# A change to a kernel

A Trainium2 kernel in Tile. Each change is traced through the code before it is run; then its result is given, and at the end why.

## The inputs

From the reference program:

~~~python
D_MODEL = 1024
BATCH = 1
SEQ = 512
DEPTH = 2
CTX_LEN = 256
GRID_W = 64
EXPAND = 2
D_INNER = EXPAND * D_MODEL
HG_KEY_DIM = 128
HG_HEADS = D_INNER // HG_KEY_DIM
HG_VAL_DIM = D_INNER // HG_HEADS
HG_CHUNK = 64
RG_BLOCK = 256
RG_HEADS = D_INNER // RG_BLOCK
RG_CONV_W = 4
RG_C = 8.0
N_HG = (DEPTH + 1) // 2
N_RG = DEPTH // 2
EPS = 1e-6
kernel_name = 'hybrid_hgrn2_rglru_prefix_dit'
F32 = jnp.float32
_drawn_inputs = setup_inputs
def setup_inputs(seed: int = 0) -> dict:
    key = jax.random.key(seed)
    ks = jax.random.split(key, 24)
    n = jax.random.normal
    D, E = D_MODEL, D_INNER
    u = jax.random.uniform(ks[21], (N_RG, 2, E), minval=0.9, maxval=0.999)
    s = u ** (1.0 / RG_C)
    return {
        'x': n(ks[0], (BATCH, SEQ, D), F32),
        'c': n(ks[1], (BATCH, D), F32),
        'ctx': n(ks[2], (BATCH, CTX_LEN, D), F32),
        'c_ctx': n(ks[3], (D,), F32),
        'ada_w': n(ks[4], (DEPTH, D, 3 * D), F32) * (0.5 * D ** -0.5),
        'ada_b': n(ks[5], (DEPTH, 3 * D), F32) * 0.02,
        'norm_g': 1.0 + 0.02 * n(ks[6], (DEPTH, D), F32),
        'final_norm_g': 1.0 + 0.02 * n(ks[7], (D,), F32),
        'hg_w_in': n(ks[8], (N_HG, D, 5 * E), F32) * D ** -0.5,
        'hg_lower_bounds': n(ks[9], (DEPTH + 1, E), F32) * 0.5,
        'hg_norm_g': 1.0 + 0.02 * n(ks[10], (N_HG, E), F32),
        'hg_w_out': n(ks[11], (N_HG, E, D), F32) * E ** -0.5,
        'rg_w_in': n(ks[12], (N_RG, D, 2 * E), F32) * D ** -0.5,
        'rg_conv_w': n(ks[13], (N_RG, RG_CONV_W, E), F32) * RG_CONV_W ** -0.5,
        'rg_conv_b': n(ks[14], (N_RG, E), F32) * 0.02,
        'rg_w_a': n(ks[15], (N_RG, 2, RG_HEADS, RG_BLOCK, RG_BLOCK), F32) * RG_BLOCK ** -0.5,
        'rg_b_a': n(ks[16], (N_RG, 2, E), F32) * 0.02,
        'rg_w_x': n(ks[17], (N_RG, 2, RG_HEADS, RG_BLOCK, RG_BLOCK), F32) * RG_BLOCK ** -0.5,
        'rg_b_x': n(ks[18], (N_RG, 2, E), F32) * 0.02,
        'rg_lambda': jnp.log(s) - jnp.log1p(-s),
        'rg_w_out': n(ks[19], (N_RG, E, D), F32) * E ** -0.5,
    }
def setup_inputs(seed=0):
    import zlib
    import numpy as np
    out = dict(_drawn_inputs(seed))
    spreads = {}
    factors = {'norm_g': 4.749,
     'final_norm_g': 8.62,
     'hg_lower_bounds': 8.0,
     'hg_norm_g': 8.0,
     'rg_b_a': 41.837,
     'rg_b_x': 30.854,
     'rg_conv_b': 3.24}
    for name, (base, spread) in spreads.items():
        noise = np.random.default_rng([zlib.crc32(name.encode()), seed]).standard_normal(out[name].shape)
        drawn = base * np.exp(spread * noise) if base else spread * noise
        out[name] = __import__('jax').numpy.asarray(drawn.astype(out[name].dtype))
    for name, factor in factors.items():
        out[name] = (out[name] * factor).astype(out[name].dtype)
    return out
~~~

## The kernel

This version passes the check below.

~~~python
from contextlib import ExitStack
import concourse.bass as bass
import concourse.tile as tile
from concourse import mybir
F32 = mybir.dt.float32
F32R = mybir.dt.float32r
U8 = mybir.dt.uint8
AF = mybir.ActivationFunctionType
ALU = mybir.AluOpType
PSUM = bass.MemoryType.PSUM
P = 128
CTX = 256
LAT = 512
NT = CTX + LAT
HN = NT // 2
ROWS, GW = 8, 64
DK = 8
NH = 16
NC = NT // P
NLEV = 7
NM = 5
RH = 8
EPS = 1e-6
_COLS = {}
_n = 0
for _name, _w in (("c", 16), ("ada_b0", 24), ("ada_b1", 24), ("norm_g", 16), ("final_g", 8), ("hg_lb", 48),
                  ("hg_g", 16), ("conv_w", 64), ("conv_b", 16), ("b_a", 32), ("b_x", 32), ("lam", 32)):
    _COLS[_name] = (_n, _w)
    _n += _w
NPRM = _n
NCST = P + 4
def view(t, off, dims):
    a = t[:]
    if isinstance(a, Nothing):
        return a
    return bass.AP(tensor=a.tensor, offset=a.offset + off, ap=[a.ap[0]] + [list(d) for d in dims])
def perm(ap):
    return ap.rearrange("p (w r) -> p r w", r=ROWS)
def grid(ap):
    return ap.rearrange("p (r w) -> p r w", w=GW)
def phase(main, weight, filler, total):
    interleave(upto(main, weight), weight, filler, total)
def upto(main, weight):
    n = 0.0
    for w in main:
        if w is not None:
            n += w
            yield w
        elif n >= weight:
            return
class Nothing:
    def __call__(self, *a, **k):
        return self
    __getattr__ = __getitem__ = __call__
    def __iter__(self):
        return iter((self, self))
    def __enter__(self):
        return self
    def __exit__(self, *a):
        return False
class Weights:
    def __init__(self, tc, nc, raw, hi, lo, aps, plan, ahead):
        self.tc, self.nc, self.rp, self.hp, self.lp = tc, nc, raw, hi, lo
        self.aps, self.plan, self.ahead = aps, plan, ahead
        self.taken, self.presplit, self.urgent = [], True, 0
        self.nraw = self.nsplit = 0
        self.slots = {}
        self.raws, self.parts = {}, {}
    def load(self, upto):
        while self.nraw < min(upto, len(self.plan)):
            i = self.nraw
            kind, *key = self.plan[i]
            pl, tag, cols = (self.slots if kind == "ada" else {}).get(self.plan[i], (self.rp, "raw", 1024))
            t = pl.tile([P, cols], F32, name=f"raw{i}", tag=tag)[:, :1024]
            src = self.aps[kind]
            for j in key:
                src = src[j]
            self.nc.sync.dma_start(t, src)
            self.raws[i] = t
            self.nraw += 1
    def split(self, upto):
        while self.nsplit < min(upto, len(self.plan)):
            i = self.nsplit
            self.nsplit += 1
            if self.plan[i][0] == "ada":
                continue
            self.load(i + 1)
            hi, lo = [pl.tile([P, cols], F32R, name=f"{n}{i}", tag=tag)[:, :1024] for n, (pl, tag, cols) in
                      zip(("hi", "lo"), self.slots.get(self.plan[i], ((self.hp, "hi", 1024), (self.lp, "lo", 1024))))]
            r = self.raws.pop(i)
            with self.tc.high_priority(self.urgent):
                self.nc.scalar.activation(hi, r, AF.Copy)
                self.nc.vector.tensor_tensor(lo, r, hi.bitcast(F32), ALU.subtract)
            self.parts[i] = (hi, lo)
    def split_to(self, *key):
        if self.plan is not None:
            self.split(self.plan.index(key) + 1)
    def get(self, *key):
        i = len(self.taken)
        self.taken.append(key)
        if self.plan is None:
            return Nothing()
        assert self.plan[i] == key, (self.plan[i], key)
        self.load(i + 1)
        self.split(i + 1)
        self.load(i + self.ahead)
        if self.presplit and i + 1 < len(self.plan) and self.plan[i + 1][0] != "ada":
            self.split(i + 2)
        return (self.raws if key[0] == "ada" else self.parts).pop(i)
def run_all(gen):
    for _ in gen or ():
        pass
def interleave(main, weight, filler, total):
    done, n = 0.0, 0.0
    for w in main:
        n += w
        while filler is not None and done < total * min(1.0, n / weight):
            try:
                done += next(filler)
            except StopIteration:
                filler = None
    run_all(filler)
def build(tc, ins, out, plan):
    nc = tc.nc
    PE, V, A = nc.tensor, nc.vector, nc.scalar
    es = ExitStack()
    pool = lambda name, bufs=1, **k: es.enter_context(tc.tile_pool(name=name, bufs=bufs, **k))
    one = pool("one")
    dps = pool("dps", 4, space=PSUM)
    aps = pool("aps", 4, space=PSUM)
    rawp, hip, lop, blkp = pool("rawp", 3), pool("hip", 3), pool("lop", 3), pool("blkp")
    def dtile(name):
        return dps.tile([P, 512], F32, name=name, tag="d")
    def atile(name):
        return aps.tile([P, 512], F32, name=name, tag="a")
    names = {"ada": "ada", "in": "hgw", "v": "hgv", "out": "hgo", "rin": "rgi", "gate": "rgg", "rout": "rgo"}
    W = Weights(tc, nc, rawp, hip, lop, {k: ins[n] for k, n in names.items()}, plan, 9)
    wget = W.get
    prm = one.tile([P, NPRM], F32, name="prm")
    nc.scalar.dma_start(prm, ins["prm"])
    cst = one.tile([P, NCST], F32, name="cst")
    nc.scalar.dma_start(cst, ins["cst"])
    masks = one.tile([P, NM, 32], U8, name="masks")
    ident, sel, ones_d, ones_v = cst[:, 0:P], cst[:, P:P + 2], cst[:, P + 2:P + 3], cst[:, P + 3:P + 4]
    x1 = one.tile([P, DK, NT], F32, name="x1")
    for k in range(DK):
        nc.sync.dma_start(x1[:, k], ins["x"][:, k])
    ones_r = one.tile([P, P], F32R, name="ones_r")
    A.activation(ones_r, ones_v.to_broadcast([P, P]), AF.Copy)
    def prm_(name, i=0, w=None):
        o, n = _COLS[name]
        return prm[:, o + i:o + i + (n if w is None else w)]
    epst = one.tile([P, 1], F32, name="epst")
    V.memset(epst, EPS)
    h_hi = one.tile([P, DK, NT], F32R, name="h_hi")
    h_lo = one.tile([P, DK, NT], F32R, name="h_lo")
    ada = [one.tile([P, 3, DK, 2], F32, name=f"ada{l}") for l in range(2)]
    amul = one.tile([P, DK, 2], F32, name="amul")
    sc = one.tile([P, DK, 32], F32, name="sc")
    V.memset(sc, 0.0)
    csig = one.tile([P, 16], F32, name="csig")
    A.activation(csig, prm_("c"), AF.Sigmoid)
    V.tensor_tensor(sc[:, :, 0:2], prm_("c").rearrange("p (k n) -> p k n", n=2),
                    csig.rearrange("p (k n) -> p k n", n=2), ALU.mult)
    def ada_block(l, b):
        ps = atile(f"ada{l}_{b}")
        for j in range(4):
            w = wget("ada", l, b, j)
            for k in range(2):
                PE.matmul(ps[32 * j:32 * j + 32, :], lhsT=sc[:, 2 * j + k, :], rhs=w[:, 512 * k:512 * k + 512],
                          start=k == 0, stop=k == 1, tile_position=(0, 32 * j))
            if j < 3:
                yield 480.0
        blk = blkp.tile([P, 512], F32, name=f"blk{l}_{b}", tag="blk")
        A.activation(blk, ps, AF.Copy)
        yield 500.0
        pt = atile(f"adat{l}_{b}")
        for m in range(4):
            PE.matmul(pt[:, 2 * m:2 * m + 2], lhsT=blk[:, P * m:P * m + P], rhs=sel,
                      start=m == 0, stop=m == 3, skip_group_check=True)
        b_ = prm_(f"ada_b{l}").rearrange("p (s d) -> p s d", s=3)
        for m in range(2):
            s, d = (m, 2 * b) if b < 4 else (2, 4 * (b - 4) + 2 * m)
            V.tensor_tensor(ada[l][:, s, d:d + 2, :], pt[:, 4 * m:4 * m + 4].rearrange("p (d n) -> p d n", n=2),
                            b_[:, s, d:d + 2][:, :, None].to_broadcast([P, 2, 2]), ALU.add)
        if b < 4:
            d = slice(2 * b, 2 * b + 2)
            V.scalar_tensor_tensor(amul[:, d], ada[l][:, 1, d], 1.0,
                                   prm_("norm_g", 8 * l + 2 * b, 2)[:, :, None].to_broadcast([P, 2, 2]),
                                   ALU.add, ALU.mult)
        yield 1000.0
    def rstd_of(accs, ones, tag, parts, between=()):
        n = sum(parts)
        pc = atile(f"ms{tag}")
        for i, a in enumerate(accs):
            for c in range(n):
                PE.matmul(pc[:, c:c + 1], lhsT=a[c], rhs=ones, start=c == 0 and i == 0,
                          stop=c == n - 1 and i == len(accs) - 1, skip_group_check=True)
        r = one.tile([P, 8], F32, name=f"r{tag}", tag="rstd")
        A.activation(r[:, :n], pc[:, :n], AF.Sqrt, bias=epst, scale=1.0)
        V.reciprocal(r[:, :n], r[:, :n])
        run_all(between)
        outs, c0 = [], 0
        for m in parts:
            pb = atile(f"rb{tag}_{c0}")
            for i in range(m):
                PE.matmul(pb[:, P * i:P * i + P], lhsT=r[:, c0 + i:c0 + i + 1].to_broadcast([P, P]), rhs=ident,
                          start=i == 0, stop=i == m - 1, skip_group_check=True)
            outs.append(pb[:, :P * m])
            c0 += m
        return outs
    def chunks(a, c):
        return [a[:, i:i + P] for i in range(c.start, c.stop, P)]
    def sumsq(accs, groups, tile_, k, c):
        i = [k in g for g in groups].index(True)
        if k == groups[i][0]:
            A.activation(accs[i][:, c], x1[:, k, c], AF.Square)
        else:
            t = tile_(f"sq{k}_{c.start}")[:, c]
            A.activation(t, x1[:, k, c], AF.Square)
            (nc.gpsimd if i == 0 and len(groups) == 3 else V).tensor_tensor(accs[i][:, c], accs[i][:, c], t, ALU.add)
    THREE = ((0, 1, 2, 3), (4, 5, 6), (7,))
    segs = (slice(0, CTX), slice(CTX, NT))
    lat = segs[1]
    def hchunk(l, k, i, rs, scr):
        c = segs[i]
        sh = ada[l][:, 0, k, 1 - i:2 - i]
        V.scalar_tensor_tensor(scr[:, c], x1[:, k, c], amul[:, k, 1 - i:2 - i], rs, ALU.mult, ALU.mult)
        to, src = (lambda a: a), scr[:, c]
        if l == 0 and i == 1:
            to, src = grid, perm(src)
        A.activation(to(h_hi[:, k, c]), src, AF.Identity, scale=1.0, bias=sh)
        V.scalar_tensor_tensor(to(h_lo[:, k, c]), src, sh, to(h_hi[:, k, c].bitcast(F32)), ALU.add, ALU.subtract)
    def mm3(ps, pairs, first=True, last=True, skip=False):
        n = len(pairs)
        for i, (wh, wl, xh, xl) in enumerate(pairs):
            PE.matmul(ps, lhsT=wh, rhs=xh, start=first and i == 0, stop=False, skip_group_check=skip)
            PE.matmul(ps, lhsT=wh, rhs=xl, start=False, stop=False, skip_group_check=skip)
            PE.matmul(ps, lhsT=wl, rhs=xh, start=False, stop=last and i == n - 1, skip_group_check=skip)
    def hpairs(w, c, ks=range(DK)):
        return [(w[0][:, P * k:P * k + P], w[1][:, P * k:P * k + P], h_hi[:, k, c], h_lo[:, k, c]) for k in ks]
    l0 = ExitStack()
    p0 = lambda name, bufs=1: l0.enter_context(tc.tile_pool(name=name, bufs=bufs))
    qp, kdp, tp, ap_, sp, rp = p0("qp"), p0("kdp"), p0("tp"), p0("ap"), p0("sp"), p0("rp")
    qqp, kkp, gsp, ktp = p0("qqp", 2), p0("kkp", 2), p0("gsp", 2), p0("ktp", 3)
    vp, tmp = p0("vp", 3), p0("tmp", 4)
    halves = (slice(0, HN), slice(HN, NT))
    st = [{} for _ in range(NH)]
    mtmp = tmp.tile([P, HN], F32, name="mtmp", tag="tmp")[:, :32 * NM]
    nc.scalar.dma_start(mtmp, ins["msk"])
    V.tensor_copy(masks, mtmp.rearrange("p (l t) -> p l t", l=NM))
    def tmpt(name):
        return tmp.tile([P, HN], F32, name=name, tag="tmp")
    def in_evac(h, ty, half, ps):
        s = st[h]
        c = halves[half]
        sg = tmpt(f"sg{h}_{ty}_{half}")
        sigmoid = A.activation(sg, ps, AF.Sigmoid)
        if ty == 0:
            V.tensor_tensor(s["q"][:, c], ps, sg, ALU.mult)
        elif ty == 3:
            V.scalar_tensor_tensor(s["gs"][:, c], ps, prm_("hg_g", h, 1), sg, ALU.mult, ALU.mult)
        else:
            f = s["T0"][:, ty - 1, c]
            V.tensor_scalar(f, sg, oml[:, h:h + 1], lbs[:, h:h + 1], ALU.mult, ALU.add)
            V.tensor_scalar(s["KK"][:, ty - 1, c], f, -1.0, 1.0, ALU.mult, ALU.add)
        return sigmoid
    def in_tiles(h, ty):
        s = st[h]
        if ty == 0:
            s["q"] = qp.tile([P, NT], F32, name=f"q{h}", tag="q")
        elif ty == 1:
            s["T0"] = tp.tile([P, 2, NT], F32, name=f"T0_{h}", tag="T0")
            s["KK"] = kkp.tile([P, 2, NT], F32, name=f"KK{h}", tag="KK")
        elif ty == 3:
            s["gs"] = gsp.tile([P, NT], F32, name=f"gs{h}", tag="gs")
    def in_item(h, ty):
        w = wget("in", h, ty)
        in_tiles(h, ty)
        for half, c in enumerate(halves):
            ps = dtile(f"in{h}_{ty}_{half}")[:, :HN]
            mm3(ps, hpairs(w, c, range(4)), last=False)
            yield 1960.0
            mm3(ps, hpairs(w, c, range(4, 8)), first=False)
            in_evac(h, ty, half, ps)
            yield 1960.0
    def v_item(g):
        for u in range(2):
            st[2 * g + u]["V"] = vp.tile([P, NC, P], F32, name=f"V{2 * g + u}", tag="V")
        pss = [dtile(f"v{g}_{b}") for b in range(3)]
        for part in range(2):
            whi, wlo = (w.rearrange("p (k e) -> p k e", k=4) for w in wget("v", g, part))
            for c in range(NC):
                t = slice(P * c, P * c + P)
                ps = pss[c // 2][:, 256 * (c % 2):256 * (c % 2) + 256]
                for k in range(4):
                    kk = 4 * part + k
                    for i, (xh, w) in enumerate(((h_hi, whi), (h_hi, wlo), (h_lo, whi))):
                        PE.matmul(ps, lhsT=xh[:, kk, t], rhs=w[:, k],
                                  start=part == 0 and k == 0 and i == 0 and c % 2 == 0,
                                  stop=part == 1 and k == 3 and i == 2 and c % 2 == 1, skip_group_check=True)
                if part == 1 and c % 2 == 1:
                    b = c // 2
                    src = pss[b].rearrange("p (c e) -> p c e", c=2)
                    for u in range(2):
                        A.activation(st[2 * g + u]["V"][:, 2 * b:2 * b + 2], src[:, :, P * u:P * u + P], AF.Copy)
                yield 1300.0
    def out_item(heads, accs=None, done=None):
        ws = [wget("out", h) for h in heads]
        gate = ada[0][:, 2]
        parts = segs if accs else halves
        for d, i in [(d, i) for i in range(2) for d in range(DK)] if accs else [(d, i) for d in range(DK) for i in range(2)]:
            e = slice(P * d, P * d + P)
            c = parts[i]
            ps = dtile(f"o{heads[0]}_{d}_{i}")[:, :c.stop - c.start]
            mm3(ps, [(w[0][:, e], w[1][:, e], st[h]["r"][0][:, c], st[h]["r"][1][:, c]) for h, w in zip(heads, ws)])
            for j, g in enumerate(segs):
                a, b = max(c.start, g.start), min(c.stop, g.stop)
                if a < b:
                    xs = x1[:, d, a:b]
                    V.scalar_tensor_tensor(xs, ps[:, a - c.start:b - c.start], gate[:, d, 1 - j:2 - j], xs,
                                           ALU.mult, ALU.add)
            if accs:
                sumsq(accs, THREE, lambda n: ktp.tile([P, NT], F32, name=n, tag="kt"), d, c)
                if d == DK - 1:
                    done(i)
            yield 490.0 * len(heads)
    def kgather(KK, kt, B):
        n = NT // (2 * B)
        A.activation(view(kt, 0, [[2 * B, n], [B, 2], [1, B]]), view(KK, 0, [[2 * B, n], [NT + B, 2], [1, B]]), AF.Copy)
    def prep(h):
        s = st[h]
        QQ = s["QQ"] = qqp.tile([P, 2, NT], F32, name=f"QQ{h}", tag="QQ")
        kd = s["kd"] = kdp.tile([P, NT], F32, name=f"kd{h}", tag="kd")
        kt = s["kt"] = ktp.tile([P, NT], F32, name=f"kt{h}_0", tag="kt")
        V.tensor_tensor(kd, s["KK"][:, 0], s["KK"][:, 1], ALU.add)
        kgather(s["KK"], kt, 1)
        V.tensor_tensor(QQ[:, 0], s["q"], s["T0"][:, 1], ALU.mult)
        V.tensor_tensor(QQ[:, 1], s["q"], s["T0"][:, 0], ALU.mult)
    def hgrn(h):
        s = st[h]
        KK, QQ, kt = s["KK"], s["QQ"], s["kt"]
        At = ap_.tile([P, NC, P], F32, name=f"A{h}", tag="A")
        D = tmpt(f"D{h}").rearrange("p (c t) -> p c t", t=64)[:, :, :32]
        ps = atile(f"dg{h}")
        for c in range(NC):
            for g in range(4):
                t = slice(P * c + 32 * g, P * c + 32 * g + 32)
                PE.matmul(ps[32 * g:32 * g + 32, 32 * c:32 * c + 32], lhsT=s["kd"][:, t], rhs=s["q"][:, t],
                          start=c == 0, stop=c == NC - 1, skip_group_check=True, tile_position=(0, 32 * g))
        A.activation(D, ps[:, :32 * NC].rearrange("p (c t) -> p c t", c=NC), AF.Copy)
        yield 1.5
        T = s["T0"]
        for l in range(NLEV):
            B = 1 << l
            n = NT // (2 * B)
            m = NT // B
            ps = atile(f"lv{h}_{l}")
            w = 64 if B == 64 else 32
            for c in range(NC):
                for g in range(P // w):
                    o = P * c + w * g
                    if B < 32:
                        rhs = view(QQ, o, [[2 * B, 16 // B], [NT + B, 2], [1, B]])
                    elif g % 2 == 0:
                        rhs = QQ[:, 1, o + w:o + 2 * w]
                    else:
                        rhs = QQ[:, 0, o - w:o]
                    PE.matmul(ps[w * g:w * g + w, w * c:w * c + w], lhsT=kt[:, o:o + w], rhs=rhs, start=c == 0,
                              stop=c == NC - 1, skip_group_check=True, tile_position=(0, w * g))
            kv = view(KK, 0, [[2 * B, n], [NT + B, 2], [1, B]])
            V.tensor_tensor(kv, kv, view(T, 1, [[2, n], [m - 1, 2], [0, B]]), ALU.mult)
            if l < NLEV - 1:
                kt = ktp.tile([P, NT], F32, name=f"kt{h}_{l + 1}", tag="kt")
                kgather(KK, kt, 2 * B)
            T2 = tp.tile([P, 2, n], F32, name=f"T{l + 1}_{h}", tag=f"T{l + 1}")
            V.tensor_tensor(T2, view(T, 0, [[m, 2], [2, n]]), view(T, 1, [[m, 2], [2, n]]), ALU.mult)
            qv = view(QQ, 0, [[2 * B, n], [NT + B, 2], [1, B]])
            V.tensor_tensor(qv, qv, view(T, m + 1, [[2, n], [-m - 1, 2], [0, B]]), ALU.mult)
            psv = ps[:, :w * NC].rearrange("p (c t) -> p c t", c=NC)
            if B < 32:
                V.copy_predicated(D, masks[:, l][:, None, :].to_broadcast([P, NC, 32]), psv)
            else:
                for g in range(P // w):
                    q = slice(w * g, w * g + w)
                    k = slice(w * (g ^ 1), w * (g ^ 1) + w)
                    A.activation(At[q, :, k], psv[q], AF.Copy)
            if B == 16:
                for g in range(4):
                    q = slice(32 * g, 32 * g + 32)
                    A.activation(At[q, :, q], D[q], AF.Copy)
            T = T2
            yield 4.0 - 0.3 * l
        for dr, cs in ((0, (0, 1, 2)), (1, (0, 1)), (0, (3, 4)), (1, (3, 4, 5))):
            ps = atile(f"kT{h}_{dr}_{cs[0]}")
            for i, c in enumerate(cs):
                PE.matmul(ps[:, P * i:P * i + P], lhsT=KK[:, dr, P * c:P * c + P], rhs=ident, is_transpose=True,
                          start=i == 0, stop=i == len(cs) - 1, skip_group_check=True)
            A.activation(KK[:, dr, P * cs[0]:P * (cs[-1] + 1)], ps[:, :P * len(cs)], AF.Copy)
        yield 2.0
        Vt = s["V"]
        S = sp.tile([P, 2, NC - 1, P], F32, name=f"S{h}", tag="S")
        chain = {0: [0, 1, 2, 3, 4, 5], 1: [1, 0, 5, 4, 3, 2]}
        slot = {(dr, c): i for dr in chain for i, c in enumerate(chain[dr][1:])}
        for part in ((0, 3), (3, 5)):
            for dr in range(2):
                ps = atile(f"U{h}_{dr}_{part[0]}")
                for i in range(part[0], part[1]):
                    c = chain[dr][i]
                    PE.matmul(ps[:, P * (i - part[0]):P * (i - part[0]) + P], lhsT=KK[:, dr, P * c:P * c + P],
                              rhs=Vt[:, c], start=i == part[0], stop=i == part[1] - 1, skip_group_check=True)
                for i in range(part[0], part[1]):
                    u = ps[:, P * (i - part[0]):P * (i - part[0]) + P]
                    if i == 0:
                        A.activation(S[:, dr, 0], u, AF.Copy)
                    else:
                        c = chain[dr][i]
                        V.scalar_tensor_tensor(S[:, dr, i], S[:, dr, i - 1], T[:, dr, c:c + 1], u, ALU.mult, ALU.add)
            yield 1.5
        if h == NH - 2:
            r_ = kkp.tile([P, 2, NT], F32R, name=f"r{h}", tag="KK")
            rhi, rlo = r_[:, 0], r_[:, 1]
        else:
            rhi, rlo = [rp.tile([P, NT], F32R, name=f"r{n}{h}", tag=f"r{n}{h % 2}") for n in ("hi", "lo")]
        s["r"] = (rhi, rlo)
        parts = halves if h < NH - 1 else segs
        pos, sqs = [], []
        for half, c_ in enumerate(parts):
            ps = atile(f"o{h}_{half}")
            cs = range(c_.start // P, c_.stop // P)
            pos.append(ps[:, :P * len(cs)])
            for i, c in enumerate(cs):
                t = slice(P * c, P * c + P)
                po = ps[:, P * i:P * i + P]
                ops = [(Vt[:, c], At[:, c])]
                if c != 0:
                    ops.append((S[:, 0, slot[0, c]], QQ[:, 1, t]))
                if c != 1:
                    ops.append((S[:, 1, slot[1, c]], QQ[:, 0, t]))
                for j, (a, b) in enumerate(ops):
                    PE.matmul(po, lhsT=a, rhs=b, start=i == 0 and j == 0, stop=c == cs[-1] and j == len(ops) - 1,
                              skip_group_check=True)
            sq = tmpt(f"sq{h}_{half}") if h < NH - 1 else ktp.tile([P, NT], F32, name=f"sq{h}_{half}", tag="kt")
            sq = sq[:, :P * len(cs)]
            A.activation(sq, pos[half], AF.Square)
            sqs.append(sq)
            if h < NH - 1:
                if half == 0:
                    shi, slo = [ktp.tile([P, NT], F32R, name=f"s{n}{h}", tag="kt") for n in ("hi", "lo")]
                A.activation(shi[:, c_], sq, AF.Copy)
                V.tensor_tensor(slo[:, c_], sq, shi[:, c_].bitcast(F32), ALU.subtract)
            yield 1.3
        if h < NH - 1:
            for half, c in enumerate(parts):
                pm = atile(f"pm{h}_{half}")[:, :HN]
                PE.matmul(pm, lhsT=ones_r, rhs=shi[:, c], start=True, stop=False)
                PE.matmul(pm, lhsT=ones_r, rhs=slo[:, c], start=False, stop=True)
                A.activation(sqs[half], pm, AF.Sqrt, bias=epst, scale=1.0)
            yield 0.5
        for half, c in enumerate(parts):
            g = s["gs"][:, c]
            if h < NH - 1:
                rs = sqs[half]
                V.reciprocal(rs, rs)
                V.tensor_tensor(rs, rs, pos[half], ALU.mult)
                V.tensor_tensor(rs, rs, g, ALU.mult)
            else:
                rs = g
                V.tensor_tensor(g, g, pos[half], ALU.mult)
                n = c.stop - c.start
                V.tensor_tensor(g, g, rstd_of([chunks(sqs[half], slice(0, n))], ones_v, f"v{half}", (n // P,))[0],
                                ALU.mult)
            if half == 0:
                A.activation(rhi[:, :CTX], rs[:, :CTX], AF.Copy)
                V.tensor_tensor(rlo[:, :CTX], rs[:, :CTX], rhi[:, :CTX].bitcast(F32), ALU.subtract)
            r0, r1 = [max(i - CTX, 0) // GW for i in (c.start, c.stop)]
            if r1:
                src = grid(rs[:, -GW * (r1 - r0):])
                A.activation(perm(rhi[:, CTX:])[:, r0:r1], src, AF.Copy)
                V.tensor_tensor(perm(rlo[:, CTX:])[:, r0:r1], src, perm(rhi[:, CTX:].bitcast(F32))[:, r0:r1],
                                ALU.subtract)
            yield 3.5
    HW = 1.5 + 28.0 - 6.3 + 2.0 + 3.0 + 1.6 + 1.5 + 7.0
    wide = [(qqp, "QQ", 2 * NT), (kkp, "KK", 2 * NT), (sp, "S", 2 * (NC - 1) * P), (qqp, "QQ", 2 * NT),
            (kkp, "KK", 2 * NT), (tp, "T0", 2 * NT)]
    for i in range(16):
        W.slots["ada", 0, i // 4, i % 4] = (rawp, "raw", 1024) if i in (10, 11) else wide[(i if i < 10 else i - 2) % 6]
    W.slots["v", 0, 0] = (wide[2], wide[0])
    acc0 = kdp.tile([P, NT], F32, name="acc0", tag="kd")
    for k in range(DK):
        sumsq([acc0], (range(DK),), lambda n: ktp.tile([P, NT], F32, name=n, tag="kt"), k, slice(0, NT))
    lbt = one.tile([P, 6, 16], F32, name="lbt")
    lbs, oml = lbt[:, 4], lbt[:, 5]
    l3 = prm_("hg_lb").rearrange("p (r h) -> p r h", r=3)
    V.tensor_tensor(lbt[:, 3], l3[:, 0], l3[:, 1], ALU.max)
    V.tensor_tensor(lbt[:, 3], lbt[:, 3], l3[:, 2], ALU.max)
    for r in range(3):
        V.tensor_tensor(lbt[:, r], l3[:, r], lbt[:, 3], ALU.subtract)
    A.activation(lbt[:, 0:3], lbt[:, 0:3], AF.Exp)
    V.tensor_tensor(lbt[:, 3], lbt[:, 0], lbt[:, 1], ALU.add)
    V.tensor_tensor(lbt[:, 3], lbt[:, 3], lbt[:, 2], ALU.add)
    V.reciprocal(lbt[:, 3], lbt[:, 3])
    V.tensor_tensor(lbs, lbt[:, 0], lbt[:, 3], ALU.mult)
    V.tensor_scalar(oml, lbs, -1.0, 1.0, ALU.mult, ALU.add)
    W.presplit = False
    rs0 = qp.tile([P, NT], F32, name="rs0", tag="q")
    block = ada_block(0, 0)
    for _ in range(3):
        next(block)
    pbs = rstd_of([chunks(acc0, slice(0, NT))], ones_d, "h0", (2, 4), block)
    for i, pb in enumerate(pbs):
        A.activation(rs0[:, segs[i]], pb, AF.Copy)
    wi = [wget("in", 0, 0)]
    first = [(ty, half, (dtile if ty < 2 else atile)(f"in0_{ty}_{half}")[:, :HN]) for ty in range(3) for half in range(2)]
    def first_in(k):
        for ty, half, ps in first:
            mm3(ps, hpairs(wi[ty], halves[half], [k]), first=k == 0, last=k == DK - 1)
    for b in range(4):
        for k in (2 * b, 2 * b + 1):
            scr = ktp.tile([P, NT], F32, name=f"scr0_{k}", tag="kt")
            for i, c in enumerate(segs):
                hchunk(0, k, i, rs0[:, c] if k else pbs[i], scr)
            if k == 0:
                wi.append(wget("in", 0, 1))
        if b < 3:
            run_all(ada_block(0, b + 1))
        if b == 0:
            wi.append(wget("in", 0, 2))
        if b == 2:
            W.split_to("v", 0, 0)
        first_in(2 * b)
        first_in(2 * b + 1)
    W.ahead, W.presplit, W.urgent = 3, True, 200
    for ty, half, ps in first:
        if half == 0:
            in_tiles(0, ty)
        evac = in_evac(0, ty, half, ps)
    spt = one.tile([P, 7, 32], F32, name="spt")
    sp8, spm8, spm16 = spt[:, 4], spt[:, 5], spt[:, 6]
    lam = prm_("lam")
    with tc.issue_after(getattr(evac, "ins", evac)):
        A.activation(spt[:, 0], lam, AF.Abs)
    A.activation(spt[:, 0], spt[:, 0], AF.Exp, scale=-1.0)
    V.tensor_scalar(spt[:, 1], spt[:, 0], 2.0, None, ALU.add)
    V.reciprocal(spt[:, 1], spt[:, 1])
    V.tensor_tensor(spt[:, 0], spt[:, 0], spt[:, 1], ALU.mult)
    V.tensor_tensor(spt[:, 1], spt[:, 0], spt[:, 0], ALU.mult)
    V.tensor_scalar(spt[:, 2], spt[:, 1], 2.0 / 17, 2.0 / 15, ALU.mult, ALU.add)
    for n in (13, 11, 9, 7, 5, 3, 1):
        V.tensor_tensor(spt[:, 2], spt[:, 2], spt[:, 1], ALU.mult)
        V.tensor_scalar(spt[:, 2], spt[:, 2], 2.0 / n, None, ALU.add)
    V.tensor_tensor(spt[:, 2], spt[:, 2], spt[:, 0], ALU.mult)
    V.tensor_scalar(spt[:, 3], lam, -1.0, 0.0, ALU.mult, ALU.max)
    V.tensor_tensor(spt[:, 2], spt[:, 2], spt[:, 3], ALU.add)
    V.tensor_scalar(sp8, spt[:, 2], 8.0, None, ALU.mult)
    V.tensor_scalar(spm8, spt[:, 2], -8.0, None, ALU.mult)
    V.tensor_scalar(spm16, spt[:, 2], -16.0, None, ALU.mult)
    prep(0)
    def weave(gen, gens, every):
        side = chain_(gens)
        for i, x in enumerate(gen):
            yield x
            if i % every == every - 1:
                next(side, None)
        run_all(side)
    def chain_(gens):
        for g in gens:
            yield from g
    def head_in(h):
        outs = out_item((h - 3, h - 2)) if h % 2 and h >= 3 else None
        yield from in_item(h, 0)
        yield from in_item(h, 1)
        yield from in_item(h, 2)
        prep(h)
        if h % 2 == 0:
            yield from v_item(h // 2)
        if h < NH - 1:
            yield from outs or ()
            yield from in_item(h, 3)
    def extra(h):
        if h in (1, 2):
            return [ada_block(0, 3 + h)]
        return [ada_block(1, h - 10)] if h >= 10 else []
    for h in range(NH):
        if h == 0:
            fill, total = [v_item(0), in_item(0, 3), weave(head_in(1), extra(1), 3)], 54700.0
        elif h < NH - 1:
            fill, total = [weave(head_in(h + 1), extra(h + 1), 3)], 47000.0 if h < NH - 2 else 23500.0
        else:
            fill, total = [in_item(h, 3), out_item((h - 3, h - 2, h - 1))], 31400.0
        interleave(hgrn(h), HW, chain_(fill), total)
    accs1 = [pl.tile([P, n], F32, name=f"acc1_{i}", tag=t)[:, :NT]
             for i, (pl, t, n) in enumerate(((kdp, "kd", NT), (qp, "q", NT), (sp, "S", 2 * (NC - 1) * P)))]
    rs1 = []
    def norm1(i):
        c = segs[i]
        rs1.extend(rstd_of([chunks(a, c) for a in accs1], ones_d, f"h1_{i}", ((c.stop - c.start) // P,)))
    run_all(out_item((NH - 1,), accs1, norm1))
    W.presplit = False
    wx = [wget("rin", 0, 0, e) for e in range(2)]
    first = [[(w, dtile(f"rc{e}")[:, :CTX]) for e, w in enumerate(wx)]]
    wg = wget("rin", 0, 1, 0)
    first.append([(w, (dtile if e < 2 else atile)(f"rl{e}")) for e, w in enumerate(wx + [wg])])
    scr = [ktp.tile([P, NT], F32, name=f"scr1_{k}", tag="kt") for k in range(2)]
    for i, c in enumerate(segs):
        for k in range(DK):
            hchunk(1, k, i, rs1[i], scr[k % 2])
            for w, ps in first[i]:
                mm3(ps, hpairs(w, c, [k]), first=k == 0, last=k == DK - 1)
    W.presplit = True
    l0.close()
    l1 = ExitStack()
    p1 = lambda name, bufs=1: l1.enter_context(tc.tile_pool(name=name, bufs=bufs))
    xbp, xrp, ggp, yp = p1("xbp", 2), p1("xrp"), p1("ggp", 2), p1("yp", 2)
    cp, ap1 = p1("cp", 4), p1("ap1", 2)
    rt = [{} for _ in range(RH)]
    gate1 = ada[1][:, 2]
    turn = {}
    def after(*names):
        stack = ExitStack()
        for n in names:
            if n in turn:
                stack.enter_context(tc.issue_after(getattr(turn[n], "ins", turn[n])))
        return stack
    def g_evac(j, e, ps):
        s = rt[j]
        if e == 0:
            s["gs"] = ggp.tile([P, 2, LAT], F32, name=f"gg{j}", tag="gg")
        with after("sqrt"):
            turn["gsig"] = A.activation(s["gs"][:, e], ps, AF.Sigmoid)
        V.tensor_tensor(s["gs"][:, e], ps, s["gs"][:, e], ALU.mult)
    def conv(j, e, i, ps):
        s = rt[j]
        if "xb" not in s:
            s["xb"] = xbp.tile([P, 2, NT], F32, name=f"xb{j}", tag="xb")
            s["xh"] = xrp.tile([P, 2, NT], F32R, name=f"xh{j}", tag="xh")
            s["xl"] = xrp.tile([P, 2, NT], F32R, name=f"xl{j}", tag="xl")
        xb = s["xb"][:, e]
        y = xb[:, segs[i]]
        n = segs[i].stop - segs[i].start
        cw = prm_("conv_w").rearrange("p (c t) -> p c t", t=4)[:, 2 * j + e]
        urgent = ExitStack()
        urgent.enter_context(tc.high_priority(400))
        A.activation(y, ps, AF.Identity, scale=cw[:, 2:3], bias=prm_("conv_b", 2 * j + e, 1))
        for tap, sh in ((1, 1), (0, 2), (3, -1)):
            src, dst = (ps[:, :n - sh], y[:, sh:]) if sh > 0 else (ps[:, 1:], y[:, :n - 1])
            V.scalar_tensor_tensor(dst, src, cw[:, tap:tap + 1], dst, ALU.mult, ALU.add)
        if i == 1:
            A.activation(s["xh"][:, e], xb, AF.Copy)
            V.tensor_tensor(s["xl"][:, e], xb, s["xh"][:, e].bitcast(F32), ALU.subtract)
        urgent.close()
    def rin(j, es):
        for x, e in es:
            w = wget("rin", j, x, e)
            for i, c in enumerate(segs):
                if x == 1 and i == 0:
                    continue
                n = c.stop - c.start
                ps = dtile(f"r{j}_{x}_{e}_{i}")[:, :n]
                mm3(ps, hpairs(w, c, range(4)), last=False)
                yield 5.1 * n
                mm3(ps, hpairs(w, c, range(4, 8)), first=False)
                if x == 1:
                    g_evac(j, e, ps)
                else:
                    conv(j, e, i, ps)
                yield 5.1 * n
    ALL = ((1, 0), (1, 1), (0, 0), (0, 1))
    def mixer(j, groups):
        s = rt[j]
        yh = s["yh"] = yp.tile([P, 2, LAT], F32R, name=f"yh{j}", tag="yh")
        yl = s["yl"] = yp.tile([P, 2, LAT], F32R, name=f"yl{j}", tag="yl")
        comb, parts = {}, {}
        for keys in groups:
            for d, jc in keys:
                if jc not in parts:
                    parts[jc] = [w.rearrange("p (d x i e) -> p d x i e", d=2, x=2, i=2) for w in wget("gate", j, jc)]
                whi, wlo = parts[jc]
                col = 16 * d + 2 * j + jc
                R = cp.tile([P, NT], F32, name=f"R{j}_{d}_{jc}", tag="R")
                Gt = cp.tile([P, NT], F32, name=f"G{j}_{d}_{jc}", tag="G")
                T = cp.tile([P, NT], F32, name=f"T{j}_{d}_{jc}", tag="T")
                comb[d, jc] = (R, Gt, T)
                for x, (dst, b) in enumerate(((R, "b_a"), (Gt, "b_x"))):
                    for half, c in enumerate(halves):
                        ps = atile(f"gt{j}_{d}_{jc}_{x}_{half}")[:, :HN]
                        mm3(ps, [(whi[:, d, x, i], wlo[:, d, x, i], s["xh"][:, i, c], s["xl"][:, i, c]) for i in range(2)])
                        with after("sqrt"):
                            turn["sig"] = A.activation(dst[:, c], ps, AF.Sigmoid, bias=prm_(b, col, 1), scale=1.0)
                    yield 1.0
                V.tensor_tensor(Gt, Gt, s["xb"][:, jc], ALU.mult)
            yield None
            for d, jc in keys:
                R, Gt, T = comb[d, jc]
                col = 16 * d + 2 * j + jc
                with after("sig", "gsig"):
                    A.activation(T, R, AF.Tanh, scale=sp8[:, col:col + 1])
                    A2 = ap1.tile([P, NT], F32, name=f"A{j}_{d}_{jc}", tag="A2")
                    A.activation(A2, R, AF.Exp, scale=spm16[:, col:col + 1])
                    turn["exp"] = A.activation(R, R, AF.Exp, scale=spm8[:, col:col + 1])
                V.scalar_tensor_tensor(T, A2, 1.0, T, ALU.add, ALU.mult)
                yield 2.0
            for d, jc in keys:
                T = comb[d, jc][2]
                with after("exp"):
                    turn["sqrt"] = A.activation(T, T, AF.Sqrt)
            for d, jc in keys:
                R, Gt, T = comb[d, jc]
                V.tensor_tensor(Gt, Gt, T, ALU.mult)
                if d == 0:
                    V.tensor_tensor_scan(T, R, Gt, 0.0, ALU.mult, ALU.add)
                else:
                    rev = lambda t, a, b: view(t, b - 1, [[-1, b - a]])
                    V.tensor_tensor_scan(rev(T, 0, CTX), rev(R, 0, CTX), rev(Gt, 0, CTX), 0.0, ALU.mult, ALU.add)
                    V.tensor_tensor_scan(rev(T, CTX, NT), rev(R, CTX, NT), rev(Gt, CTX, NT), T[:, 0:1],
                                         ALU.mult, ALU.add)
                    y = T[:, CTX:]
                    V.tensor_tensor(y, y, comb[0, jc][2][:, CTX:], ALU.add)
                    V.tensor_tensor(y, y, s["gs"][:, jc], ALU.mult)
                    A.activation(yh[:, jc], y, AF.Copy)
                    V.tensor_tensor(yl[:, jc], y, yh[:, jc].bitcast(F32), ALU.subtract)
                yield 3.0
    def add_out(ps, d, early=400, c=lat):
        xs = x1[:, d, c]
        with tc.high_priority(early):
            V.scalar_tensor_tensor(xs, ps, gate1[:, d, 0:1], xs, ALU.mult, ALU.add)
    def rout(j, early=400):
        s = rt[j]
        ws = [wget("rout", 2 * j + e) for e in range(2)]
        for d in range(DK):
            e = slice(P * d, P * d + P)
            ps = dtile(f"ro{j}_{d}")
            mm3(ps, [(ws[u][0][:, e], ws[u][1][:, e], s["yh"][:, u], s["yl"][:, u]) for u in range(2)])
            add_out(ps, d, early)
            yield 1300.0
    for i in range(2):
        for e in range(2):
            conv(0, e, i, first[i][e][1])
    g_evac(0, 0, first[1][2][1])
    run_all(rin(0, ALL[1:2]))
    for j in range(RH):
        last = j == RH - 1
        m = mixer(j, (((0, 0), (1, 0), (0, 1), (1, 1)),))
        if j < RH - 2:
            phase(m, 8.0, rin(j + 1, ALL[:2]), 10400.0)
            phase(m, 20.0, chain_([rin(j + 1, ALL[2:])] + ([rout(j - 1)] if j else [])), 26000.0 if j else 15600.0)
        elif not last:
            phase(m, 8.0, rin(j + 1, ALL[2:]), 15600.0)
            phase(m, 20.0, rout(j - 1), 10400.0)
        else:
            phase(m, 8.0, rin(j, ALL[:2]), 10400.0)
            run_all(m)
    run_all(rout(RH - 2, 0))
    j = RH - 1
    s = rt[j]
    accs2 = [cp.tile([P, NT], F32, name=f"acc2{i}", tag="R") for i in range(3)]
    ws = [wget("rout", 2 * j + e) for e in range(2)]
    def part(d, us, c):
        e = slice(P * d, P * d + P)
        return [(ws[u][0][:, e], ws[u][1][:, e], s["yh"][:, u, c], s["yl"][:, u, c]) for u in us]
    pss = []
    for d in range(DK):
        ps = (dtile if d < 4 else atile)(f"ro{j}_{d}")
        mm3(ps, part(d, (0,), slice(0, LAT)), last=d >= 5, skip=True)
        if d < 5:
            pss.append(ps)
        else:
            add_out(ps, d, 0)
    H, rsf = LAT // 2, []
    fin = [[pl.tile([P, 2, NT], F32, name=f"fin{i}_{t}", tag=t)[:].rearrange("p u n -> p (u n)")[:, :4 * H]
            .rearrange("p (k n) -> p k n", k=4) for pl, t in o] for i, o in
           enumerate((((xbp, "xb"), (xbp, "xb")), ((xrp, "xh"), (xrp, "xl"))))]
    def stats(i):
        cx = slice(CTX + H * i, CTX + H * i + H)
        rsf.extend(rstd_of([chunks(a, cx) for a in accs2], ones_d, f"f{i}", (2,)))
    for i in range(2):
        c = slice(H * i, H * i + H)
        cx = slice(CTX + H * i, CTX + H * i + H)
        for d in range(DK):
            ps = pss[d][:, c] if d < 5 else (dtile if i else atile)(f"ro{j}_{d}_{i}")[:, :H]
            mm3(ps, part(d, (1,), c), first=d >= 5, last=d >= 5 or i == 1, skip=True)
            add_out(ps, d, 0, cx)
            sumsq(accs2, THREE, lambda n: cp.tile([P, NT], F32, name=n, tag="G"), d, cx)
            if i == 1 and d == 4:
                stats(0)
    stats(1)
    for i, rs in enumerate(rsf):
        c = slice(H * i, H * i + H)
        cx = slice(CTX + H * i, CTX + H * i + H)
        for k in range(DK):
            o = fin[i][k // 4][:, k % 4]
            V.scalar_tensor_tensor(o, x1[:, k, cx], prm_("final_g", k, 1), rs, ALU.mult, ALU.mult)
            if k % 2:
                (nc.sync if k % 4 == 1 else nc.scalar).dma_start(out[:, k - 1:k + 1, c],
                                                                 fin[i][k // 4][:, k % 4 - 1:k % 4 + 1])
    l1.close()
    es.close()
    return W.taken
def _layout(inp):
    import numpy as np
    a = {k: np.asarray(v) for k, v in inp.items()}
    f = np.float32
    chan = lambda v: v.reshape(-1, P).T
    x = a["x"][0].reshape(ROWS, GW, 1024).transpose(1, 0, 2).reshape(LAT, 1024)
    xs = np.concatenate([a["ctx"][0], x], 0)
    o = {}
    o["x"] = xs.T.reshape(DK, P, NT).transpose(1, 0, 2)
    pr = {
        "c": np.stack([chan(a["c"][0]), chan(a["c_ctx"])], -1).reshape(P, 16),
        "ada_b0": chan(a["ada_b"][0]), "ada_b1": chan(a["ada_b"][1]),
        "norm_g": chan(a["norm_g"].reshape(-1)), "final_g": chan(a["final_norm_g"]),
        "hg_lb": chan(a["hg_lower_bounds"].reshape(-1)), "hg_g": chan(a["hg_norm_g"].reshape(-1)),
        "conv_w": a["rg_conv_w"][0].reshape(4, 16, P).transpose(2, 1, 0).reshape(P, 64),
        "conv_b": chan(a["rg_conv_b"].reshape(-1)), "b_a": chan(a["rg_b_a"].reshape(-1)),
        "b_x": chan(a["rg_b_x"].reshape(-1)), "lam": chan(a["rg_lambda"].reshape(-1)),
    }
    o["prm"] = np.concatenate([pr[k] for k in _COLS], 1)
    cst = np.zeros((P, NCST), f)
    cst[:, :P] = np.eye(P)
    for j in range(4):
        for n in range(2):
            cst[32 * j + n, P + n] = 1.0
    cst[:, P + 2] = 1.0 / 1024
    cst[:, P + 3] = 1.0 / 128
    msk = np.zeros((P, 32 * NM), f)
    i = np.arange(P)
    for l in range(NM):
        msk[:, 32 * l:32 * l + 32] = ((i % 32 >> l)[:, None] ^ (i[:32] >> l)[None, :]) == 1
    o["cst"], o["msk"] = cst, msk
    w = a["ada_w"].reshape(2, DK, P, 3, 1024)
    blocks = [np.concatenate([w[:, :, :, 0, 256 * b:256 * b + 256], w[:, :, :, 1, 256 * b:256 * b + 256]], -1)
              for b in range(4)]
    blocks += [w[:, :, :, 2, 512 * b:512 * b + 512] for b in range(2)]
    w = np.stack(blocks, 1)
    o["ada"] = w.reshape(2, 6, 4, 2, P, 512).transpose(0, 1, 2, 4, 3, 5).reshape(2, 6, 4, P, 1024)
    w = a["hg_w_in"][0].reshape(DK, P, 5, NH, P)
    o["hgw"] = w[:, :, [0, 2, 3, 4]].transpose(3, 2, 1, 0, 4).reshape(NH, 4, P, 1024)
    w = w[:, :, 1].reshape(2, 4, P, NH // 2, 2 * P)
    o["hgv"] = w.transpose(3, 0, 2, 1, 4).reshape(NH // 2, 2, P, 1024)
    o["hgo"] = a["hg_w_out"][0].reshape(NH, P, 1024)
    w = a["rg_w_in"][0].reshape(DK, P, 2, RH, 2, P)
    o["rgi"] = w.transpose(3, 2, 4, 1, 0, 5).reshape(RH, 2, 2, P, 1024)
    w = np.stack([a["rg_w_a"][0], a["rg_w_x"][0]], 1).reshape(2, 2, RH, 2, P, 2, P)
    o["rgg"] = w.transpose(2, 5, 4, 0, 1, 3, 6).reshape(RH, 2, P, 1024)
    o["rgo"] = a["rg_w_out"][0].reshape(16, P, 1024)
    return {k: np.ascontiguousarray(v) for k, v in o.items()}
def kernel(**inputs):
    import numpy as _np
    import concourse.bacc as _bacc
    from concourse.bass_utils import run_bass_kernel_spmd as _run
    nc = _bacc.Bacc("TRN2", target_bir_lowering=False, num_devices=1)
    arrays, ins = {}, {}
    for name, a in _layout(inputs).items():
        arrays[f"in_{name}_dram"] = a
        ins[name] = nc.dram_tensor(f"in_{name}_dram", a.shape, mybir.dt.from_np(a.dtype), kind="ExternalInput").ap()
    out = nc.dram_tensor("out_0_dram", (P, DK, LAT), F32, kind="ExternalOutput").ap()
    plan = build(Nothing(), Nothing(), Nothing(), None)
    with tile.TileContext(nc) as tc:
        build(tc, ins, out, plan)
    r = _run(nc, [arrays], core_ids=[0])
    o = _np.asarray(r.results[0]["out_0_dram"])
    o = o.transpose(2, 1, 0).reshape(GW, ROWS, 1024).transpose(1, 0, 2)
    return _np.ascontiguousarray(o.reshape(1, LAT, 1024))
~~~

## The check

Each version is built for the chip and then run in the instruction-level simulator with its race detector on. The run must end, and the outputs must be finite and agree with the reference within bounds. A version can fail by a data race, a semaphore race, a deadlock, NaN or inf, wrong values, a read of memory that it has not written, or a refusal by the build. The simulator fills memory that was never written with NaN and refuses most reads of bytes that still belong to an earlier tile. Tile gives a tile its slot at its first write; tiles of one tag take their slots in the order in which the code first writes them, while other ready work may be reordered; a deadlock over slots is found when the kernel is built.

## Change 1, to the kernel above

~~~diff
--- before.py
+++ after.py
@@ -748,8 +748,8 @@
             phase(m, 8.0, rin(j + 1, ALL[2:]), 15600.0)
             phase(m, 20.0, rout(j - 1), 10400.0)
         else:
-            phase(m, 8.0, rin(j, ALL[:2]), 10400.0)
-            run_all(m)
+            phase(m, 4.0, None, 1.0)
+            interleave(m, 6.0, rin(j, ALL[:2]), 10400.0)
     run_all(rout(RH - 2, 0))
     j = RH - 1
     s = rt[j]
~~~

### Trace

1. The diff has one hunk, in the `else` branch taken only at j = RH-1 = 7.
   - `phase(m, 8.0, rin(j, ALL[:2]), 10400.0)` becomes `phase(m, 4.0, None, 1.0)`, so the first stretch of the mixer has no filler.
   - `run_all(m)` becomes `interleave(m, 6.0, rin(j, ALL[:2]), 10400.0)`, so the two gate projections are emitted among the tanh/exp stage.
   - Touched: emission order of `rin(7, (1,0),(1,1))`, tag "d" PSUM tiles, tag "gg", weight tags raw/hi/lo, `turn["gsig"]`, and the plan order. No shape or index changes.

2. Does weight 4.0 cut the mixer short? The mixer's one group has four keys, each with two `yield 1.0`, so n reaches 8, then `yield None`. `upto` tests `n >= weight` only on a None, so all eight are yielded and it returns at the None with 8 >= 4. The returned `for` does not close `m`, which the caller still holds. Python accepts the None filler: `while filler is not None` is skipped, and `run_all(None)` iterates `gen or ()`.

3. Is `s["gs"]` of rt[7] written before the mixer reads it? The read is `V.tensor_tensor(y, y, s["gs"][:, jc], ALU.mult)` in the last loop, first at key (1,0). `m` resumes with four `yield 2.0`. Each `rin` step yields 5.1*512 = 2611.2, four steps in all (i == 0 is skipped for x == 1).
   - n=2: bound 3466.7, done 2611.2 then 5222.4. The second step has run `g_evac(7, 0, ps)`, which creates `gg7`.
   - n=4: bound 6933.3, done 7833.6: first half of e=1.
   - n=6: bound 10400, done 10444.8: `g_evac(7, 1, ps)` has run.
   - n=8 and later: nothing more is drawn.
   Both halves of `gs` are thus emitted before the fourth tanh/exp key, before the sqrt loop and the final loop. Tile sees write then read and orders them.

4. Does the weight plan still match? The plan comes from a dry run of the same code, whose control flow does not depend on the tiles. Order for j=7 is now gate(7,0), gate(7,1), rin(7,1,0), rin(7,1,1), then rout 12, 13. The assert in `get` compares equal lists.

5. Can the three hi/lo slots lock? Before j=7, rout 10, rout 11 and presplit gate(7,0) fill three.
   - Getting gate(7,0) presplits gate(7,1) into rout 10's slot; `rout(5)` was fully emitted.
   - Getting gate(7,1) presplits rin(7,1,0) into rout 11's slot.
   - Getting rin(7,1,0) presplits rin(7,1,1) into gate(7,0)'s slot; all gate matmuls precede the None.
   - Getting rin(7,1,1) presplits rout 12 into gate(7,1)'s slot; rout 13 takes rin(7,1,0)'s and rout 14 takes rin(7,1,1)'s, both fully used by then.
   Each reuse has its old readers earlier in code. Raw tiles run at most one past the split, within three.

6. PSUM and "gg": each rin tile is one bank of tag "d" (512 fp32), opened, accumulated over two `mm3` calls, then evacuated before the next. No other "d" tile is opened between its halves. Accumulation has `start` on its first matmul only, in its own bank. `gg7` takes the slot of `gg5`, whose reads ended in mixer 5.

7. Could the issue edges close a cycle? `g_evac` uses `after("sqrt")`, where `turn["sqrt"]` is still mixer 6's last sqrt. The tanh of key 1 follows `gsig` of e=0; the last key follows `gsig` of e=1. Every edge runs from an earlier instruction to a later one, and step 5 shows slot releases also point backward. No cycle forms.

8. Sigmoid now sits between tanh/exp work. That may cost table switches; the Trainium skill's ScalarE page says the compiler places a load before an activation that needs one, so values hold. Operands `h_hi` and `h_lo` were last written by `hchunk(1, ...)`, long before, so the later reads see the same data.

9. Forecast: arithmetic is unchanged and only the order moved. The riskiest access is the late read of `s["gs"]`, closed by the draw count at n=6 with `g_evac(j, e, ps)` already emitted. No fault was found, so a pass is expected.

Verdict before the run: it passes the check (chance of passing: 95 in 100).

### Result

The version passed the check.

## Why change 1 passed

A near version read memory that it had not written, or went out of bounds:

~~~text
RuntimeError: Attempt to read data for sbuf tensor gg7_16525 (id: 1368) accessed memory that's potentially conflicting with
  - gg5_15043 (line 628, 
~~~

From that version to this one:

~~~diff
--- before.py
+++ after.py
@@ -750,5 +750,5 @@
         else:
             phase(m, 4.0, None, 1.0)
-            interleave(m, 24.0, rin(j, ALL[:2]), 10400.0)
+            interleave(m, 6.0, rin(j, ALL[:2]), 10400.0)
     run_all(rout(RH - 2, 0))
     j = RH - 1
~~~

The weakest point is `V.tensor_tensor(y, y, s["gs"][:, jc], ALU.mult)`. Tile orders accesses by their place in the code, so `g_evac(7, e, ps)` must be emitted before that read; this rule comes from the code and the message.

After the None, the mixer yields four 2.0 and four 3.0, and each `rin` draw adds 5.1*512 = 2611.2. A half of `gg7` is written only on draws 2 and 4. With `interleave(m, 6.0, ...)` draws 1 and 2 come at n=2, draw 3 at n=4 and draw 4 at n=6 (bound 10400 against 7833.6 done). Both halves precede the final loop.

With 24.0, draw 1 comes at n=2, draw 2 at n=8 (bound 3466.7), draw 3 at n=14 (6066.7) and draw 4 at n=20 (8666.7). Key (1,0) reads half 0 after draw 2 and is served. Key (1,1) reads half 1 before its yield at n=20, so before draw 4. The tag "gg" has two slots, so `gg7` reuses that of `gg5`, and its unwritten half is still `gg5`'s. The message names exactly these two tiles; it does not show the reading instruction, which is likely this multiply.

On a chip. No chip run of this version is shown, and a pass in the simulator leaves that open.

The trace in hindsight. The forecast was right. Step 3 decided it: its recounted draws (two at n=2, one at n=4, one at n=6) put both writes before the last loop, and the near version's failure confirms that this count is the deciding one. One count in step 5 is loose: "at most one past the split" holds at the end of each `get`, but inside it `self.load(i + self.ahead)` runs before `self.split(i + 2)`, so raw tiles are two past the split for that moment, still within the three slots. No other step of it fails. The slot reuses in step 5 and the edges in step 7 recount as stated, and the passing build settles the doubts about a slot cycle and about the plan's assert. Step 6's pairing of `gg7` with `gg5` is the pair in the message.

To carry over. When a filler that produces a tile is interleaved with the code that reads it, count the draws at each yield and check that the writing draw is emitted before the reading statement, for every half of the tile.
